# A change to a kernel

A Trainium2 kernel in Tile for eight cores. Each change is traced through the code before it is run; then its result is given, and at the end why.

## The inputs

From the reference program:

~~~python
D_MODEL = 2048
BATCH = 1
SEQ = 256
DEPTH = 2
SSD_HEADS = 32
SSD_HEAD_DIM = 64
SSD_WIDTH = SSD_HEADS * SSD_HEAD_DIM
SSD_STATE = 128
SSD_GROUPS = 4
SSD_CONV = 4
SSD_CHUNK = 128
SSD_CONV_DIM = SSD_WIDTH + 2 * SSD_GROUPS * SSD_STATE
DT_MIN = 0.001
DT_MAX = 0.1
SB_HEADS = 16
SB_HEAD_DIM = 128
SB_WIDTH = SB_HEADS * SB_HEAD_DIM
SB_BLOCK = 128
IN_DIM = SSD_WIDTH + SSD_CONV_DIM + SSD_HEADS + 3 * SB_WIDTH
MIX_WIDTH = SSD_WIDTH + SB_WIDTH
POOL_WINDOWS = (2, 4, 8, 16)
POOL_GROUP = D_MODEL // len(POOL_WINDOWS)
D_FF = 4 * D_MODEL
EPS = 1e-6
kernel_name = 'hybrid_ssd_stickbreak_pool_trunk'
_drawn_inputs = setup_float32
def setup_float32(seed: int = 0) -> dict:
    key = jax.random.key(0)
    ks = jax.random.split(key, 20)
    ne = (DEPTH + 1) // 2
    no = DEPTH // 2
    f32 = jnp.float32
    def normal(k, shape, s):
        return jax.random.normal(k, shape, f32) * s
    def gain(k, shape):
        return 1.0 + 0.02 * jax.random.normal(k, shape, f32)
    dt0 = jnp.exp(jax.random.uniform(ks[5], (ne, SSD_HEADS), f32, math.log(DT_MIN), math.log(DT_MAX)))
    return {
        'x': normal(ks[0], (BATCH, SEQ, D_MODEL), 1.0),
        'hyb_norm': gain(ks[1], (ne, D_MODEL)),
        'hyb_w_in': normal(ks[2], (ne, D_MODEL, IN_DIM), D_MODEL ** -0.5),
        'ssd_conv_w': normal(ks[3], (ne, SSD_CONV, SSD_CONV_DIM), SSD_CONV ** -0.5),
        'ssd_conv_b': normal(ks[4], (ne, SSD_CONV_DIM), 0.02),
        'ssd_dt_bias': dt0 + jnp.log(-jnp.expm1(-dt0)),
        'ssd_a_log': jnp.log(jax.random.uniform(ks[6], (ne, SSD_HEADS), f32, 1.0, 16.0)),
        'ssd_d': 1.0 + 0.1 * jax.random.normal(ks[7], (ne, SSD_HEADS), f32),
        'ssd_out_norm': gain(ks[8], (ne, SSD_WIDTH)),
        'sb_q_norm': gain(ks[9], (ne, SB_HEAD_DIM)),
        'sb_k_norm': gain(ks[10], (ne, SB_HEAD_DIM)),
        'hyb_w_out': normal(ks[11], (ne, MIX_WIDTH, D_MODEL), MIX_WIDTH ** -0.5),
        'pool_norm': gain(ks[12], (no, D_MODEL)),
        'pool_w': normal(ks[13], (no, len(POOL_WINDOWS), POOL_GROUP, POOL_GROUP), POOL_GROUP ** -0.5),
        'pool_b': normal(ks[14], (no, D_MODEL), 0.02),
        'pool_scale': gain(ks[15], (no, D_MODEL)),
        'mlp_norm': gain(ks[16], (DEPTH, D_MODEL)),
        'mlp_w_up': normal(ks[17], (DEPTH, D_MODEL, D_FF), D_MODEL ** -0.5),
        'mlp_w_down': normal(ks[18], (DEPTH, D_FF, D_MODEL), D_FF ** -0.5),
    }
def setup_float32(seed=0):
    import zlib
    import numpy as np
    out = dict(_drawn_inputs(seed))
    spreads = {}
    factors = {'ssd_conv_b': 3.349,
     'ssd_out_norm': 4.717,
     'sb_q_norm': 8.0,
     'sb_k_norm': 21.883,
     'pool_norm': 19.87,
     'pool_b': 15.188,
     'pool_scale': 17.9,
     'mlp_norm': 2.772}
    for name, (base, spread) in spreads.items():
        noise = np.random.default_rng([zlib.crc32(name.encode()), seed]).standard_normal(out[name].shape)
        drawn = base * np.exp(spread * noise) if base else spread * noise
        out[name] = __import__('jax').numpy.asarray(drawn.astype(out[name].dtype))
    for name, factor in factors.items():
        out[name] = (out[name] * factor).astype(out[name].dtype)
    return out
def setup_inputs():
    return {k: jnp.asarray(v).astype(jnp.bfloat16) for k, v in setup_float32(0).items()}
~~~

## The kernel

This version passes the check below. Lines that stand in the diff are not repeated here, as marked.

~~~python
import ml_dtypes
import numpy as np
from concourse import bass, mybir
ALL = ("core_a", "core_b", "hbm")
GR = [list(range(8))]
BF = mybir.dt.bfloat16
F32 = mybir.dt.float32
# ... lines 8 to 13 stand in the diff
        "mlp_norm": (None, ALL),
        "pool_norm": (None, ALL),
        "pool_b": (None, ALL),
        "pool_scale": (None, ALL),
        "ssd_out_norm": (None, ALL),
        "ssd_dt_bias": (None, ALL),
        "ssd_a_log": (None, ALL),
        "ssd_d": (None, ALL),
        "pool_w": (None, ("core_a", "core_b"), None, "hbm"),
        "mlp_w_up": (None, None, ALL),
        "mlp_w_down": (None, ALL, None),
    }
def const_tables():
    i = np.arange(128)
    ident = np.eye(128)
    uinc = (i[:, None] <= i[None, :]) * 1.0
    ustr = (i[:, None] < i[None, :]) * 1.0
    lstr = (i[:, None] > i[None, :]) * 1.0
    ones = np.ones((128, 128))
    c = np.concatenate([ident, uinc, ones, uinc, ustr, lstr], axis=1)
    pool = np.zeros((4, 128, 3, 128))
    for g, win in enumerate((2, 4, 8, 16)):
        t, tp = i[:, None], i[None, :]
        band = (t <= tp) & (t > tp - win)
        pool[g, :, 0, :] = band / np.minimum(tp + 1, win) - ident
        pool[g, :, 1, :] = band / win - ident
        pool[g, :, 2, :] = ((t - 128) > tp - win) / win
    pair = np.zeros((4, 128, 8))
    for g in range(4):
        pair[g, :, 2 * g : 2 * g + 2] = 1.0
    b = ml_dtypes.bfloat16
    return c.astype(b), pool.reshape(4, 128, 384).astype(b), pair.astype(b)
def kernel(tc, ins, outs):
    nc = tc.nc
    V, S, G, T = nc.vector, nc.scalar, nc.gpsimd, nc.tensor
    cst_np, pool_np, pair_np = const_tables()
    cst_d = nc.inline_tensor(cst_np, name="cst_tab")
    pool_d = nc.inline_tensor(pool_np, name="pool_tab")
    pair_d = nc.inline_tensor(pair_np, name="pair_tab")
    import contextlib
    with contextlib.ExitStack() as es:
# ... lines 55 to 70 stand in the diff
            nc.sync.dma_start(out=xt[h][:], in_=x[0, h * 128 : (h + 1) * 128, :])
        ident, uinc, ones = cst[:, 0:128], cst[:, 128:256], cst[:, 256:384]
        mask3 = cst[:, 128:512]
# ... lines 74 to 79 stand in the diff
            return w_in[0, :, bass.ds(idx * n + base, n)].rearrange("(k p) c -> p k c", p=128)
        w_xbc = wp.tile([128, 16, 512], BF, name="w_xbc")
        w_vz = wp.tile([128, 16, 516], BF, name="w_vz")
        w_vdt, w_z = w_vz[:, :, 0:260], w_vz[:, :, 260:516]
        w_qk = wp.tile([128, 16, 512], BF, name="w_qk")
        for kq in range(2):
            ks = slice(kq * 8, kq * 8 + 8)
            nc.sync.dma_start(out=w_xbc[:, ks, 0:256], in_=wcols(sp, 2048, 256)[:, ks, :])
            nc.sync.dma_start(out=w_xbc[:, ks, 256:384], in_=wcols(sp, 4096, 128, 2)[:, ks, :])
            nc.sync.dma_start(out=w_xbc[:, ks, 384:512], in_=wcols(sp, 4608, 128, 2)[:, ks, :])
        nc.sync.dma_start(out=w_vdt[:, :, 256:260], in_=wcols(sp, 5120, 4))
        nc.sync.dma_start(out=w_vdt[:, :, 0:256], in_=wcols(sp, 9248, 256))
        nc.sync.dma_start(out=w_z, in_=wcols(sp, 0, 256))
        nc.sync.dma_start(out=w_qk[:, :, 0:256], in_=wcols(sp, 5152, 256))
# ... lines 94 to 100 stand in the diff
        rowld(8, 4, cw[0, :, bass.ds((ap_ // 2) * 128 + 2048, 128)])
        rowld(12, 4, cw[0, :, bass.ds((ap_ // 2) * 128 + 2560, 128)])
        rowld(16, 2, rows2(cb[0, bass.ds(ap_ * 256, 256)]))
        rowld(18, 1, rows2(cb[0, bass.ds((ap_ // 2) * 128 + 2048, 128)]))
        rowld(19, 1, rows2(cb[0, bass.ds((ap_ // 2) * 128 + 2560, 128)]))
        rowld(20, 2, rows2(ins["ssd_out_norm"][0, :]))
        rowld(22, 1, rows2(ins["sb_q_norm"][0, :]))
        rowld(23, 1, rows2(ins["sb_k_norm"][0, :]))
# ... lines 109 to 156 stand in the diff
        def rsqrt_(out, in_, scale, eps):
            V.tensor_scalar(out=out, in0=in_, scalar1=scale, scalar2=eps, op0=OP.mult, op1=OP.add)
# ... lines 159 to 172 stand in the diff
                    T.transpose(tr[:, j, :], xt[h][:, k * 128 : (k + 1) * 128], ident)
                V.tensor_tensor(
                    out=hT[:, q * 8 : q * 8 + 8, h * 128 : (h + 1) * 128],
                    in0=tr[:],
# ... lines 177 to 192 stand in the diff
                o = dst_ps[:, h * 128 : (h + 1) * 128]
                T.matmul(o, lhsT=ones, rhs=hi[:], start=True, stop=False)
# ... lines 195 to 225 stand in the diff
                for k in range(kq * 8, kq * 8 + 8):
                    T.matmul(
                        pb[b][:], lhsT=w_xbc[:, k, b * 128 : b * 128 + 128], rhs=hT[:, k, :],
                        start=(k == 0), stop=(k == 15),
                    )
# ... lines 231 to 237 stand in the diff
                op0=OP.mult, op1=OP.add,
            )
            for tap in range(3):
                V.scalar_tensor_tensor(
                    out=acc[:], in0=xp[:, b, 1 + tap : 257 + tap], scalar=vc[:, w0 + tap : w0 + tap + 1], in1=acc[:],
# ... lines 243 to 250 stand in the diff
                T.matmul(
                    pv[:], lhsT=hT[:, k, h * 128 : h * 128 + 128], rhs=w_vdt[:, k, :], start=(k == 0), stop=(k == 15)
                )
            V.scalar_tensor_tensor(
# ... lines 255 to 263 stand in the diff
        V.scalar_tensor_tensor(out=dt[:], in0=dtr[:], scalar=0.0, in1=dta[:], op0=OP.max, op1=OP.add)
# ... lines 265 to 278 stand in the diff
                if sb == lb:
                    T.matmul(sg[:, h, :], lhsT=Lh[:, sb, h, :], rhs=uinc, start=True, stop=True)
                else:
                    T.matmul(sg[:, h, :], lhsT=Lh[:, 0, h, :], rhs=ones, start=True, stop=False)
                    T.matmul(sg[:, h, :], lhsT=Dh[:, h, :], rhs=uinc, start=False, stop=True)
            S.activation(out=E[:, i, :], in_=sg[:].rearrange("p a b -> p (a b)"), func=ACT.Exp)
# ... lines 285 to 299 stand in the diff
                T.transpose(xtp[:, b, :], xc[:, b, c * 128 : c * 128 + 128], ident)
            V.tensor_tensor(
                out=xdt[:, c, :].rearrange("p (a b) -> p a b", a=4),
                in0=xtp[:].rearrange("p a (q b) -> p (a q) b", q=2),
# ... lines 304 to 315 stand in the diff
        for h in range(4):
            b, q = h // 2, (h % 2) * 64
            hs = slice(h * 64, h * 64 + 64)
# ... lines 319 to 328 stand in the diff
            V.tensor_tensor(out=gT[:, b, :], in0=t1[:], in1=zs[:, b, :], op=OP.mult)
            S.activation(out=gsq[:, b, :], in_=gT[:, b, :], func=ACT.Square)
        gss_ps = ps_ms.tile([128, 2], F32, name="ms")
        for c in range(2):
            for b in range(2):
                T.matmul(
# ... lines 335 to 341 stand in the diff
                (r,) = cc.sems
                inc = cc.remote_dma_broadcast_einops(dst, src, remote_sem=r, repeat=pat)
                cc.wait_inc(r, inc, acquire=[dst])
        def reduce_cols(dst, src):
            with tc.collective(replica_groups=GR, shared_outs=[dst], shared_ins=[src], sems=1) as cc:
# ... lines 347 to 378 stand in the diff
                )
            V.tensor_scalar(
# ... lines 381 to 387 stand in the diff
            )
            qtp = ps_ms.tile([128, 4, 128], BF, name="ms")
            for i in range(4):
                T.transpose(qtp[:, i, :], qh[:, i, :], ident)
            for i in range(2):
                V.tensor_scalar(
                    out=qkT[:, 2 * i : 2 * i + 2, h * 128 : h * 128 + 128], in0=qtp[:, 2 * i : 2 * i + 2, :],
                    scalar1=qn[:, i : i + 1], scalar2=None, op0=OP.mult,
                )
        for a in range(2):
# ... lines 398 to 414 stand in the diff
            T.matmul(bt[:, 128:256], lhsT=lstr, rhs=s[:, 128:256], start=True, stop=False)
# ... lines 416 to 446 stand in the diff
        def send_norm(tag, h, xb, gcol):
# ... lines 448 to 493 stand in the diff
                for n in range(4):
                    for k in range(2 * kk, 2 * kk + 2):
                        T.matmul(
# ... lines 497 to 534 stand in the diff
                T.matmul(yp2[:], lhsT=mtab[:, 256:384], rhs=zb[0][:], start=False, stop=True)
            x3[h] = ct(f"x3_{h}", [128, 256], F32)
# ... lines 537 to 553 stand in the diff
~~~

## The check

Each version is built for the chip and then run in the instruction-level simulator with its race detector on. The run must end, and the outputs must be finite and agree with the reference within bounds. A version can fail by a data race, a semaphore race, a deadlock, NaN or inf, wrong values, a read of memory that it has not written, or a refusal by the build. The simulator fills memory that was never written with NaN and refuses most reads of bytes that still belong to an earlier tile. Tile gives a tile its slot at its first write; tiles of one tag take their slots in the order in which the code first writes them, while other ready work may be reordered; a deadlock over slots is found when the kernel is built.

## Change 1, to the kernel above

~~~diff
--- before.py
+++ after.py
@@ -8,6 +8,7 @@
 ACT = mybir.ActivationFunctionType
 OP = mybir.AluOpType
 EPS = 1e-6
+SYNC = mybir.DependencyInfo(mybir.DependencyClass.Sync, mybir.DependencyReason.DATA)
 D = 2048
 def input_shard_spec():
     return {
@@ -55,16 +56,22 @@
         wp = es.enter_context(tc.tile_pool(name="wp", bufs=1))
         cp = es.enter_context(tc.tile_pool(name="cp", bufs=1))
         tp = es.enter_context(tc.tile_pool(name="tp", bufs=2))
+        mx_es = contextlib.ExitStack()
+        mp = mx_es.enter_context(tc.tile_pool(name="mp", bufs=1))
+        mt = mx_es.enter_context(tc.tile_pool(name="mt", bufs=2))
         ps_dn = es.enter_context(tc.psum_pool(name="ps_dn", bufs=4))
         ps_up = es.enter_context(tc.psum_pool(name="ps_up", bufs=2))
         ps_ms = es.enter_context(tc.psum_pool(name="ps_ms", bufs=2))
+        S.preload_act_table_set("natural_log_exp_and_others")
+        def mc(name, shape, dt):
+            return mp.tile(shape, dt, name=name)
         def ct(name, shape, dt):
             return cp.tile(shape, dt, name=name)
         x = ins["x"]
-        xt = [ct(f"xt{h}", [128, D], BF) for h in range(2)]
+        xt = [tp.tile([128, D], BF, name="allx_m") for h in range(2)]
         cst = ct("cst", [128, 768], BF)
-        rows_h = ct("rows_h", [16, 128], BF)
-        rows_s = ct("rows_s", [30, 128], BF)
+        rows_h = mc("rows_h", [16, 128], BF)
+        rows_s = mc("rows_s", [30, 128], BF)
         nc.scalar.dma_start(out=rows_h[:], in_=ins["hyb_norm"][0, :].rearrange("(a b) -> a b", b=128))
         nc.scalar.dma_start(out=cst[:], in_=cst_d[:, :])
         for h in range(2):
@@ -74,6 +81,7 @@
         ustr, lstr = cst[:, 512:640], cst[:, 640:768]
         sp = nc.sync.partition_id()
         ap_ = nc.scalar.partition_id()
+        gp = nc.gpsimd.partition_id()
         w_in = ins["hyb_w_in"]
         def wcols(eng_pid, base, n, div=1):
             idx = eng_pid if div == 1 else eng_pid // div
@@ -94,7 +102,7 @@
         nc.sync.dma_start(out=w_qk[:, :, 256:512], in_=wcols(sp, 7200, 256))
         cw, cb = ins["ssd_conv_w"], ins["ssd_conv_b"]
         def rowld(r, n, ap):
-            nc.scalar.dma_start(out=rows_s[r : r + n, :], in_=ap)
+            (nc.scalar if r < 20 else nc.gpsimd).dma_start(out=rows_s[r : r + n, :], in_=ap)
         rows2 = lambda ap: ap.rearrange("(a b) -> a b", b=128)
         rowld(0, 4, cw[0, :, bass.ds(ap_ * 256, 128)])
         rowld(4, 4, cw[0, :, bass.ds(ap_ * 256 + 128, 128)])
@@ -109,48 +117,52 @@
         rowld(24, 2, rows2(ins["mlp_norm"][0, :]))
         rowld(26, 2, rows2(ins["mlp_norm"][1, :]))
         rowld(28, 2, rows2(ins["pool_norm"][0, :]))
-        sml = ct("sml", [128, 12], BF)
-        nc.scalar.dma_start(out=sml[:, 0:4], in_=ins["ssd_dt_bias"][0, :].partition_broadcast(128))
-        nc.scalar.dma_start(out=sml[:, 4:8], in_=ins["ssd_a_log"][0, :].partition_broadcast(128))
-        nc.scalar.dma_start(out=sml[:, 8:12], in_=ins["ssd_d"][0, :].partition_broadcast(128))
-        pair = ct("pair", [128, 8], BF)
-        nc.scalar.dma_start(out=pair[:], in_=pair_d[bass.ds(ap_ // 2, 1), :, :].rearrange("a p s -> (a p) s"))
+        sml = mc("sml", [128, 12], BF)
+        nc.gpsimd.dma_start(out=sml[:, 0:4], in_=ins["ssd_dt_bias"][0, :].partition_broadcast(128))
+        nc.gpsimd.dma_start(out=sml[:, 4:8], in_=ins["ssd_a_log"][0, :].partition_broadcast(128))
+        nc.gpsimd.dma_start(out=sml[:, 8:12], in_=ins["ssd_d"][0, :].partition_broadcast(128))
+        pair = mc("pair", [128, 8], BF)
+        nc.gpsimd.dma_start(out=pair[:], in_=pair_d[bass.ds(gp // 2, 1), :, :].rearrange("a p s -> (a p) s"))
+        hist = []
+        wdeps = {"n": 4, "after": None}
+        def wload(out, in_):
+            d = nc.sync.dma_start(out=out, in_=in_)
+            if len(hist) >= wdeps["n"]:
+                tc.add_manual_dep(d.ins, hist[-wdeps["n"]].ins.name, SYNC, reason="few in flight")
+            if wdeps["after"] is not None:
+                tc.add_manual_dep(d.ins, wdeps["after"].ins.name, SYNC, reason="behind the exchange")
+                wdeps["after"] = None
+            hist.append(d)
         w_out = wp.tile([128, 4, D], BF, name="w_out")
         wo = ins["hyb_w_out"]
-        nc.sync.dma_start(
-            out=w_out[:, 0:2, :], in_=wo[0, bass.ds(sp * 256, 256), :].rearrange("(k p) c -> p k c", p=128)
-        )
-        nc.sync.dma_start(
-            out=w_out[:, 2:4, :], in_=wo[0, bass.ds(sp * 256 + 2048, 256), :].rearrange("(k p) c -> p k c", p=128)
-        )
+        for k in range(2):
+            src = wo[0, bass.ds(sp * 256 + 2048 * k, 256), :].rearrange("(k p) c -> p k c", p=128)
+            for j in range(2):
+                wload(w_out[:, 2 * k + j, :], src[:, j, :])
         xo = ct("xo", [128, 2, 256], BF)
-        nc.sync.dma_start(out=xo[:], in_=x[0, :, bass.ds(sp * 256, 256)].rearrange("(h p) c -> p h c", p=128))
-        w_up = [None, None]
-        w_dn = [None, None]
-        def load_up(layer, names):
+        wload(xo[:], x[0, :, bass.ds(sp * 256, 256)].rearrange("(h p) c -> p h c", p=128))
+        w_up, w_dn = [[None] * 2, [None] * 2], [[None] * 2, [None] * 2]
+        def load_up(layer, q, pool, name):
             src = ins["mlp_w_up"][layer].rearrange("(k p) c -> p k c", p=128)
-            ts = []
-            for q in range(2):
-                t = wp.tile([128, 16, 512], BF, name=names[q])
-                nc.sync.dma_start(out=t[:], in_=src[:, :, q * 512 : q * 512 + 512])
-                ts.append(t)
-            return ts
-        def load_dn(layer, names):
+            w_up[layer][q] = t = pool.tile([128, 16, 512], BF, name=name)
+            for k in range(0, 16, 2):
+                wload(t[:, k : k + 2, :], src[:, k : k + 2, q * 512 : q * 512 + 512])
+        def load_dn(layer, q, pool, name):
             src = ins["mlp_w_down"][layer].rearrange("(k p) c -> p k c", p=128)
-            ts = []
-            for q in range(2):
-                t = wp.tile([128, 4, D], BF, name=names[q])
-                nc.sync.dma_start(out=t[:], in_=src[:, q * 4 : q * 4 + 4, :])
-                ts.append(t)
-            return ts
-        w_up[0] = load_up(0, ("w_up0a", "w_up0b"))
+            w_dn[layer][q] = t = pool.tile([128, 4, D], BF, name=name)
+            for k in range(4):
+                for n in range(2):
+                    wload(t[:, k, n * 1024 : n * 1024 + 1024], src[:, q * 4 + k, n * 1024 : n * 1024 + 1024])
+        load_up(0, 0, wp, "w_up0a")
+        load_up(0, 1, wp, "w_up0b")
         w_pl = wp.tile([128, 4, 256], BF, name="w_pl")
-        nc.sync.dma_start(out=w_pl[:], in_=ins["pool_w"][0, 0].rearrange("(k p) c -> p k c", p=128))
+        wload(w_pl[:], ins["pool_w"][0, 0].rearrange("(k p) c -> p k c", p=128))
         mtab = ct("mtab", [128, 384], BF)
-        nc.sync.dma_start(out=mtab[:], in_=pool_d[bass.ds(sp // 2, 1), :, :].rearrange("a p s -> (a p) s"))
+        wload(mtab[:], pool_d[bass.ds(sp // 2, 1), :, :].rearrange("a p s -> (a p) s"))
         plb = ct("plb", [128, 2, 256], BF)
-        nc.sync.dma_start(out=plb[:, 0, :], in_=ins["pool_b"][0, :].partition_broadcast(128))
-        nc.sync.dma_start(out=plb[:, 1, :], in_=ins["pool_scale"][0, :].partition_broadcast(128))
+        wload(plb[:, 0, :], ins["pool_b"][0, :].partition_broadcast(128))
+        wload(plb[:, 1, :], ins["pool_scale"][0, :].partition_broadcast(128))
+        load_dn(0, 0, wp, "w_xbc")
         def inv_sqrt(out, in_):
             S.activation(out=out, in_=in_, func=ACT.Ln)
             S.activation(out=out, in_=out, func=ACT.Exp, scale=-0.5)
@@ -159,14 +171,14 @@
             inv_sqrt(out, out)
         g_ps = ps_ms.tile([128, 16], BF, name="ms")
         T.transpose(g_ps[:], rows_h[:], ident[0:16, 0:16])
-        g_h = ct("g_h", [128, 16], F32)
+        g_h = mc("g_h", [128, 16], F32)
         V.tensor_copy(g_h[:], g_ps[:])
-        hT = ct("hT", [128, 16, 256], BF)
-        ss0 = ct("ss0", [128, 2], F32)
+        hT = mc("hT", [128, 16, 256], BF)
+        ss0 = mc("ss0", [128, 2], F32)
         junk = ct("junk", [128, 256], BF)
         junk2 = tp.tile([128, 8, 256], BF, name="po")
-        for h in range(2):
-            for q in range(2):
+        for q in range(2):
+            for h in range(2):
                 tr = ps_dn.tile([128, 8, 128], BF, name="dn")
                 for j in range(8):
                     k = q * 8 + j
@@ -177,16 +189,17 @@
                     in1=g_h[:, q * 8 : q * 8 + 8].unsqueeze(2).to_broadcast([128, 8, 128]),
                     op=OP.mult,
                 )
+        for h in range(2):
             S.activation(out=junk2[:].rearrange("p a b -> p (a b)"), in_=xt[h][:], func=ACT.Square, accum_out=ss0[:, h : h + 1])
-        rx = ct("rx", [128, 2], F32)
+        rx = mc("rx", [128, 2], F32)
         rsqrt_(rx[:], ss0[:], 1.0 / D, EPS)
-        epsx = ct("epsx", [128, 2], F32)
+        epsx = mc("epsx", [128, 2], F32)
         V.tensor_scalar(out=epsx[:], in0=ss0[:], scalar1=EPS / D, scalar2=EPS * EPS, op0=OP.mult, op1=OP.add)
         def row_bcast(dst_ps, col):
             for h in range(2):
-                hi = tp.tile([128, 128], BF, name="dg_hi")
-                lo = tp.tile([128, 128], BF, name="dg_lo")
-                df = tp.tile([128, 128], F32, name="dg_f")
+                hi = mt.tile([128, 128], BF, name="dg_hi")
+                lo = mt.tile([128, 128], BF, name="dg_lo")
+                df = mt.tile([128, 128], F32, name="dg_f")
                 V.tensor_scalar(out=df[:], in0=ident, scalar1=col[:, h : h + 1], scalar2=None, op0=OP.mult)
                 V.tensor_copy(hi[:], df[:])
                 V.tensor_sub(lo[:], df[:], hi[:])
@@ -195,31 +208,32 @@
                 T.matmul(o, lhsT=ones, rhs=lo[:], start=False, stop=True)
         rxb_ps = ps_ms.tile([128, 256], F32, name="ms")
         row_bcast(rxb_ps, rx)
-        rxb = ct("rxb", [128, 256], F32)
+        rxb = mc("rxb", [128, 256], F32)
         S.copy(rxb[:], rxb_ps[:])
         vr_ps = ps_ms.tile([128, 30], BF, name="ms")
         T.transpose(vr_ps[:], rows_s[:], ident[0:30, 0:30])
         vc = ct("vc", [128, 30], F32)
         V.tensor_copy(vc[:], vr_ps[:])
-        smf = ct("smf", [128, 12], F32)
+        smf = mc("smf", [128, 12], F32)
         V.tensor_copy(smf[:], sml[:])
-        dcol = ct("dcol", [128, 2], F32)
+        dcol = mc("dcol", [128, 2], F32)
         for b in range(2):
             for q in range(2):
                 V.tensor_copy(dcol[q * 64 : q * 64 + 64, b : b + 1], smf[q * 64 : q * 64 + 64, 8 + 2 * b + q : 9 + 2 * b + q])
-        nega = ct("nega", [128, 4], F32)
+        nega = mc("nega", [128, 4], F32)
         S.activation(out=nega[:], in_=smf[:, 4:8], func=ACT.Exp)
-        pair_f = ct("pair_f", [128, 8], F32)
+        pair_f = mc("pair_f", [128, 8], F32)
         V.tensor_copy(pair_f[:], pair[:])
         def silu(dst, src_f32, n, tag):
-            e = tp.tile([128, n], F32, name="e_" + tag)
+            e = mt.tile([128, n], F32, name="e_" + tag)
+            V.tensor_scalar(out=src_f32, in0=src_f32, scalar1=-80.0, scalar2=None, op0=OP.max)
             S.activation(out=e[:], in_=src_f32, func=ACT.Exp, scale=-1.0)
-            V.tensor_scalar(out=e[:], in0=e[:], scalar1=1.0, scalar2=None, op0=OP.add)
-            V.reciprocal(e[:], e[:])
+            S.activation(out=e[:], in_=e[:], func=ACT.Ln, bias=1.0)
+            S.activation(out=e[:], in_=e[:], func=ACT.Exp, scale=-1.0)
             V.tensor_tensor(out=dst, in0=e[:], in1=src_f32, op=OP.mult)
-        xp = ct("xp", [128, 4, 260], BF)
+        xp = mc("xp", [128, 4, 260], BF)
         V.memset(xp[:, :, 0:4], 0.0)
-        xc = ct("xc", [128, 4, 256], BF)
+        xc = mc("xc", [128, 4, 256], BF)
         pb = [ps_dn.tile([128, 256], F32, name="dn") for _ in range(4)]
         for kq in range(2):
             for b in range(4):
@@ -231,7 +245,7 @@
         wcol = {0: 0, 1: 4, 2: 8, 3: 12}
         for b in (2, 3, 0, 1):
             V.tensor_tensor(out=xp[:, b, 4:260], in0=pb[b][:], in1=rxb[:], op=OP.mult)
-            acc = tp.tile([128, 256], F32, name="cacc")
+            acc = mt.tile([128, 256], F32, name="cacc")
             w0 = wcol[b]
             V.tensor_scalar(
                 out=acc[:], in0=xp[:, b, 4:260], scalar1=vc[:, w0 + 3 : w0 + 4], scalar2=vc[:, 16 + b : 17 + b],
@@ -243,8 +257,8 @@
                     op0=OP.mult, op1=OP.add,
                 )
             silu(xc[:, b, :], acc[:], 256, "c")
-        vb = ct("vb", [128, 2, 256], BF)
-        dtr = ct("dtr", [128, 2, 4], F32)
+        vb = mc("vb", [128, 2, 256], BF)
+        dtr = mc("dtr", [128, 2, 4], F32)
         for h in range(2):
             pv = ps_up.tile([128, 260], F32, name="up")
             for k in range(16):
@@ -255,9 +269,9 @@
                 out=dtr[:, h, :], in0=pv[:, 256:260], scalar=rx[:, h : h + 1], in1=smf[:, 0:4], op0=OP.mult, op1=OP.add
             )
             S.activation(out=vb[:, h, :], in_=pv[:, 0:256], func=ACT.Copy, scale=rx[:, h : h + 1])
-        dta = ct("dta", [128, 2, 4], F32)
-        dt = ct("dt", [128, 2, 4], F32)
-        da = ct("da", [128, 2, 4], F32)
+        dta = mc("dta", [128, 2, 4], F32)
+        dt = mc("dt", [128, 2, 4], F32)
+        da = mc("da", [128, 2, 4], F32)
         S.activation(out=dta[:], in_=dtr[:], func=ACT.Abs)
         S.activation(out=dta[:], in_=dta[:], func=ACT.Exp, scale=-1.0)
         S.activation(out=dta[:], in_=dta[:], func=ACT.Ln, bias=1.0)
@@ -265,14 +279,14 @@
         V.scalar_tensor_tensor(
             out=da[:], in0=dt[:], scalar=-1.0, in1=nega[:].unsqueeze(1).to_broadcast([128, 2, 4]), op0=OP.mult, op1=OP.mult
         )
-        Lh = ct("Lh", [128, 2, 4, 128], BF)
-        Dh = ct("Dh", [128, 4, 128], BF)
+        Lh = mc("Lh", [128, 2, 4, 128], BF)
+        Dh = mc("Dh", [128, 4, 128], BF)
         for c in range(2):
             for h in range(4):
                 V.tensor_scalar(out=Lh[:, c, h, :], in0=lstr, scalar1=da[:, c, h : h + 1], scalar2=None, op0=OP.mult)
         for h in range(4):
             V.tensor_scalar(out=Dh[:, h, :], in0=ones, scalar1=da[:, 1, h : h + 1], scalar2=None, op0=OP.mult)
-        E = ct("E", [128, 3, 512], BF)
+        E = mc("E", [128, 3, 512], BF)
         for i, (sb, lb) in enumerate(((0, 0), (0, 1), (1, 1))):
             sg = ps_ms.tile([128, 4, 128], F32, name="ms")
             for h in range(4):
@@ -285,15 +299,15 @@
         cbp = ps_ms.tile([128, 3, 128], F32, name="ms")
         T.matmul(cbp[:, 0:2, :].rearrange("p a b -> p (a b)"), lhsT=xc[:, 2, 0:128], rhs=xc[:, 3, :], start=True, stop=True)
         T.matmul(cbp[:, 2, :], lhsT=xc[:, 2, 128:256], rhs=xc[:, 3, 128:256], start=True, stop=True)
-        cbm = ct("cbm", [128, 3, 128], BF)
+        cbm = mc("cbm", [128, 3, 128], BF)
         V.tensor_tensor(out=cbm[:].rearrange("p a b -> p (a b)"), in0=cbp[:].rearrange("p a b -> p (a b)"), in1=mask3, op=OP.mult)
-        W = ct("W", [128, 3, 4, 128], BF)
+        W = mc("W", [128, 3, 4, 128], BF)
         for i in range(3):
             V.tensor_tensor(
                 out=W[:, i, :, :], in0=E[:, i, :].rearrange("p (a b) -> p a b", a=4),
                 in1=cbm[:, i, :].unsqueeze(1).to_broadcast([128, 4, 128]), op=OP.mult,
             )
-        xdt = ct("xdt", [128, 2, 256], BF)
+        xdt = mc("xdt", [128, 2, 256], BF)
         for c in range(2):
             xtp = ps_ms.tile([128, 2, 128], BF, name="ms")
             for b in range(2):
@@ -304,12 +318,12 @@
                 in1=dt[:, c, :].unsqueeze(2).to_broadcast([128, 4, 64]),
                 op=OP.mult,
             )
-        zs = ct("zs", [128, 2, 256], BF)
+        zs = mc("zs", [128, 2, 256], BF)
         for b in range(2):
             pz = ps_dn.tile([128, 256], F32, name="dn")
             for k in range(16):
                 T.matmul(pz[:], lhsT=w_z[:, k, b * 128 : b * 128 + 128], rhs=hT[:, k, :], start=(k == 0), stop=(k == 15))
-            zr = tp.tile([128, 256], F32, name="zr")
+            zr = mt.tile([128, 256], F32, name="cacc")
             V.tensor_tensor(out=zr[:], in0=pz[:], in1=rxb[:], op=OP.mult)
             silu(zs[:, b, :], zr[:], 256, "c")
         yp = ps_dn.tile([128, 2, 256], F32, name="dn")
@@ -319,10 +333,10 @@
             T.matmul(yp[q : q + 64, b, 0:128], lhsT=xdt[:, 0, hs], rhs=W[:, 0, h, :], start=True, stop=True)
             T.matmul(yp[q : q + 64, b, 128:256], lhsT=xdt[:, 0, hs], rhs=W[:, 1, h, :], start=True, stop=False)
             T.matmul(yp[q : q + 64, b, 128:256], lhsT=xdt[:, 1, hs], rhs=W[:, 2, h, :], start=False, stop=True)
-        gT = ct("gT", [128, 2, 256], BF)
-        gsq = ct("gsq", [128, 2, 256], BF)
+        gT = mc("gT", [128, 2, 256], BF)
+        gsq = mc("gsq", [128, 2, 256], BF)
         for b in range(2):
-            t1 = tp.tile([128, 256], F32, name="cacc")
+            t1 = mt.tile([128, 256], F32, name="cacc")
             V.scalar_tensor_tensor(
                 out=t1[:], in0=xc[:, b, :], scalar=dcol[:, b : b + 1], in1=yp[:, b, :], op0=OP.mult, op1=OP.add
             )
@@ -335,7 +349,7 @@
                     gss_ps[:, c : c + 1], lhsT=gsq[:, b, c * 128 : c * 128 + 128], rhs=ones[:, 0:1],
                     start=(b == 0), stop=(b == 1),
                 )
-        gss = ct("gss", [128, 2], F32)
+        gss = mc("gss", [128, 2], F32)
         V.tensor_copy(gss[:], gss_ps[:])
         def gather(dst, src, pat="R p f -> S p R f"):
             with tc.collective(replica_groups=GR, shared_outs=[dst], sems=1) as cc:
@@ -347,32 +361,18 @@
                 (r,) = cc.sems
                 inc = cc.remote_dma_broadcast_einops(dst, src, remote_sem=r, reduce="R p S f -> S p f", op=OP.add)
                 cc.wait_inc(r, inc, acquire=[dst], acquire_for_writing=[src])
-        gsa = ct("gsa", [128, 8, 2], F32)
+        mT = ct("mT", [128, 4, 256], BF)
+        gsa = mc("gsa", [128, 8, 2], F32)
         gather(gsa[:], gss[:])
-        gsm = ct("gsm", [128, 2, 8], F32)
-        V.tensor_tensor(
-            out=gsm[:], in0=gsa[:].rearrange("p s h -> p h s"), in1=pair_f[:].unsqueeze(1).to_broadcast([128, 2, 8]),
-            op=OP.mult,
-        )
-        gr = ct("gr", [128, 2], F32)
-        V.reduce_sum(out=gr[:], in_=gsm[:], axis=mybir.AxisListType.X)
-        rsqrt_(gr[:], gr[:], 1.0 / 512, EPS)
-        grb_ps = ps_ms.tile([128, 256], F32, name="ms")
-        row_bcast(grb_ps, gr)
-        mT = ct("mT", [128, 4, 256], BF)
-        for b in range(2):
-            V.scalar_tensor_tensor(
-                out=mT[:, b, :], in0=gT[:, b, :], scalar=vc[:, 20 + b : 21 + b], in1=grb_ps[:], op0=OP.mult, op1=OP.mult
-            )
-        qn = ct("qn", [128, 2], F32)
+        qn = mc("qn", [128, 2], F32)
         V.tensor_scalar(out=qn[:, 0:1], in0=vc[:, 22:23], scalar1=128 ** -0.5, scalar2=None, op0=OP.mult)
         V.tensor_copy(qn[:, 1:2], vc[:, 23:24])
-        qkT = ct("qkT", [128, 4, 256], BF)
+        qkT = mc("qkT", [128, 4, 256], BF)
         for h in range(2):
             pq = ps_up.tile([128, 512], F32, name="up")
             for k in range(16):
                 T.matmul(pq[:], lhsT=hT[:, k, h * 128 : h * 128 + 128], rhs=w_qk[:, k, :], start=(k == 0), stop=(k == 15))
-            qs = tp.tile([128, 4], F32, name="qs")
+            qs = mt.tile([128, 4], F32, name="qs")
             for i in range(4):
                 S.activation(
                     out=junk[:, 0:128], in_=pq[:, i * 128 : i * 128 + 128], func=ACT.Square, accum_out=qs[:, i : i + 1]
@@ -381,7 +381,7 @@
                 out=qs[:], in0=qs[:], scalar1=1.0 / 128, scalar2=epsx[:, h : h + 1], op0=OP.mult, op1=OP.add
             )
             inv_sqrt(qs[:], qs[:])
-            qh = tp.tile([128, 4, 128], BF, name="qh")
+            qh = mt.tile([128, 4, 128], BF, name="qh")
             V.tensor_tensor(
                 out=qh[:], in0=pq[:].rearrange("p (a b) -> p a b", a=4), in1=qs[:].unsqueeze(2).to_broadcast([128, 4, 128]),
                 op=OP.mult,
@@ -398,17 +398,15 @@
             zp = ps_dn.tile([128, 384], F32, name="dn")
             T.matmul(zp[:, 0:256], lhsT=qkT[:, 2 + a, 0:128], rhs=qkT[:, a, :], start=True, stop=True)
             T.matmul(zp[:, 256:384], lhsT=qkT[:, 2 + a, 128:256], rhs=qkT[:, a, 128:256], start=True, stop=True)
-            l = tp.tile([128, 384], F32, name="sp_l")
+            l = mt.tile([128, 384], F32, name="e_c")
             S.activation(out=l[:], in_=zp[:], func=ACT.Abs)
             S.activation(out=l[:], in_=l[:], func=ACT.Exp, scale=-1.0)
             S.activation(out=l[:], in_=l[:], func=ACT.Ln, bias=1.0)
-            s = tp.tile([128, 384], BF, name="sp_s")
+            s = mt.tile([128, 384], BF, name="sp_s")
             V.scalar_tensor_tensor(out=s[:], in0=zp[:], scalar=0.0, in1=l[:], op0=OP.max, op1=OP.add)
-            for c in (0, 2):
-                G.tensor_tensor(
-                    out=s[:, c * 128 : c * 128 + 128], in0=s[:, c * 128 : c * 128 + 128], in1=ustr, op=OP.mult
-                )
-            lb = tp.tile([128, 384], F32, name="sp_b")
+            smask = s[:].rearrange("p (a b) -> p a b", a=3)[:, 0:3:2, :]
+            V.tensor_tensor(out=smask, in0=smask, in1=ustr.unsqueeze(1).to_broadcast([128, 2, 128]), op=OP.mult)
+            lb = mt.tile([128, 384], F32, name="cacc")
             V.scalar_tensor_tensor(out=lb[:], in0=zp[:], scalar=0.0, in1=l[:], op0=OP.min, op1=OP.subtract)
             bt = ps_dn.tile([128, 384], F32, name="dn")
             T.matmul(bt[:, 0:128], lhsT=lstr, rhs=s[:, 0:128], start=True, stop=True)
@@ -416,31 +414,42 @@
             T.matmul(bt[:, 128:256], lhsT=ones, rhs=s[:, 256:384], start=False, stop=True)
             T.matmul(bt[:, 256:384], lhsT=lstr, rhs=s[:, 256:384], start=True, stop=True)
             V.tensor_sub(lb[:], lb[:], bt[:])
-            w = tp.tile([128, 384], BF, name="sp_w")
+            w = mt.tile([128, 384], BF, name="sp_w")
             S.activation(out=w[:], in_=lb[:], func=ACT.Exp)
-            for c in (0, 2):
-                G.tensor_tensor(
-                    out=w[:, c * 128 : c * 128 + 128], in0=w[:, c * 128 : c * 128 + 128], in1=ustr, op=OP.mult
-                )
+            wmask = w[:].rearrange("p (a b) -> p a b", a=3)[:, 0:3:2, :]
+            last_v = V.tensor_tensor(out=wmask, in0=wmask, in1=ustr.unsqueeze(1).to_broadcast([128, 2, 128]), op=OP.mult)
             av = ps_ms.tile([128, 256], F32, name="ms")
             T.matmul(av[:, 0:128], lhsT=vb[:, 0, a * 128 : a * 128 + 128], rhs=w[:, 0:128], start=True, stop=True)
             T.matmul(av[:, 128:256], lhsT=vb[:, 0, a * 128 : a * 128 + 128], rhs=w[:, 128:256], start=True, stop=False)
-            T.matmul(av[:, 128:256], lhsT=vb[:, 1, a * 128 : a * 128 + 128], rhs=w[:, 256:384], start=False, stop=True)
-            S.copy(mT[:, 2 + a, :], av[:])
-        w_dn[0] = load_dn(0, ("w_xbc", "w_vz"))
-        w_up[1] = load_up(1, ("w_qk", "w_out"))
-        bsc = ct("bsc", [128, 256], F32)
-        G.tensor_tensor(out=bsc[:], in0=plb[:, 0, :], in1=plb[:, 1, :], op=OP.mult)
-        rs = {}
+            last_t = T.matmul(av[:, 128:256], lhsT=vb[:, 1, a * 128 : a * 128 + 128], rhs=w[:, 256:384], start=False, stop=True)
+            last_s = S.copy(mT[:, 2 + a, :], av[:])
+        with tc.issue_after(last_v.ins), tc.issue_after(last_t.ins), tc.issue_after(last_s.ins):
+            gsm = mc("gsm", [128, 2, 8], F32)
+            V.tensor_tensor(
+                out=gsm[:], in0=gsa[:].rearrange("p s h -> p h s"), in1=pair_f[:].unsqueeze(1).to_broadcast([128, 2, 8]),
+                op=OP.mult,
+            )
+            gr = mc("gr", [128, 2], F32)
+            V.reduce_sum(out=gr[:], in_=gsm[:], axis=mybir.AxisListType.X)
+            rsqrt_(gr[:], gr[:], 1.0 / 512, EPS)
+            grb_ps = ps_ms.tile([128, 256], F32, name="ms")
+            row_bcast(grb_ps, gr)
+            for b in range(2):
+                V.scalar_tensor_tensor(
+                    out=mT[:, b, :], in0=gT[:, b, :], scalar=vc[:, 20 + b : 21 + b], in1=grb_ps[:], op0=OP.mult, op1=OP.mult
+                )
+        mx_es.close()
+        dp = es.enter_context(tc.tile_pool(name="dp", bufs=1))
+        es.enter_context(tc.manual_schedule())
         def evac_and_reduce(tag, h, banks):
             po = tp.tile([128, 8, 256], BF, name="po")
             pof = po[:].rearrange("p a b -> p (a b)")
             for n in range(4):
                 o = pof[:, n * 512 : n * 512 + 512]
                 if n % 2 == 0:
+                    V.tensor_copy(o, banks[n][:])
+                else:
                     S.copy(o, banks[n][:])
-                else:
-                    V.tensor_copy(o, banks[n][:])
             dst = ct(f"rs_{tag}{h}", [128, 256], BF)
             reduce_cols(dst[:], po[:])
             return dst
@@ -448,46 +457,56 @@
             tr = ps_ms.tile([128, 2, 128], BF, name="ms")
             for j in range(2):
                 T.transpose(tr[:, j, :], xb[:, j * 128 : j * 128 + 128], ident)
-            xg = ct(f"xg_{tag}{h}", [128, 2, 128], BF)
+            xg = ct(f"xg_{tag}{h}", [128, 258], BF)
+            S.activation(out=junk[:, 0:256], in_=xb[:], func=ACT.Square, accum_out=xg[:, 256:258].bitcast(F32))
             V.tensor_tensor(
-                out=xg[:], in0=tr[:], in1=vc[:, gcol : gcol + 2].unsqueeze(2).to_broadcast([128, 2, 128]), op=OP.mult
-            )
-            ss = ct(f"ss_{tag}{h}", [128, 1], F32)
-            S.activation(out=junk[:, 0:256], in_=xb[:], func=ACT.Square, accum_out=ss[:])
-            allx = (
-                tp.tile([128, 8, 256], BF, name="allx_p") if tag == "p" else cp.tile([128, 8, 256], BF, name=f"xt{h}")
-            )
-            gather(allx[:], xg[:].rearrange("p a b -> p (a b)"))
-            alls = ct(f"alls_{tag}{h}", [128, 8, 1], F32)
-            gather(alls[:], ss[:])
+                out=xg[:, 0:256].rearrange("p (a b) -> p a b", a=2), in0=tr[:],
+                in1=vc[:, gcol : gcol + 2].unsqueeze(2).to_broadcast([128, 2, 128]), op=OP.mult,
+            )
+            allx = tp.tile([128, 8, 258], BF, name="allx_" + ("p" if tag == "p" else "m"))
+            gather(allx[:], xg[:])
+            return allx
+        def mean_sq(tag, h, allx):
             tot = ct(f"tot_{tag}{h}", [128, 1], F32)
-            V.reduce_sum(out=tot[:], in_=alls[:].rearrange("p a b -> p (a b)"), axis=mybir.AxisListType.X)
+            V.reduce_sum(out=tot[:], in_=allx[:, :, 256:258].bitcast(F32).rearrange("p a b -> p (a b)"), axis=mybir.AxisListType.X)
             V.tensor_scalar(out=tot[:], in0=tot[:], scalar1=1.0 / D, scalar2=EPS, op0=OP.mult, op1=OP.add)
-            return allx, tot
-        def mlp(layer, h, allx):
+            return tot
+        def mlp(layer, h, allx, hooks):
+            def hook(i):
+                for fn in hooks.get(i, ()):
+                    fn()
             u = tp.tile([128, 8, 128], BF, name="u")
+            first = None
             for g in range(2):
                 pu = ps_up.tile([128, 4, 128], F32, name="up")
                 for f in range(4):
-                    c0 = f * 128
+                    hook(g * 4 + f)
                     for k in range(16):
-                        T.matmul(
-                            pu[:, f, :], lhsT=w_up[layer][g][:, k, c0 : c0 + 128],
+                        m = T.matmul(
+                            pu[:, f, :], lhsT=w_up[layer][g][:, k, f * 128 : f * 128 + 128],
                             rhs=allx[:, k // 2, (k % 2) * 128 : (k % 2) * 128 + 128], start=(k == 0), stop=(k == 15),
                         )
+                        marks.setdefault((layer, h, g * 4 + f), m)
                 r = tp.tile([128, 4, 128], BF, name="r")
                 S.activation(out=r[:], in_=pu[:], func=ACT.Relu)
                 V.tensor_tensor(out=u[:, g * 4 : g * 4 + 4, :], in0=r[:], in1=r[:], op=OP.mult)
             banks = [ps_dn.tile([128, 512], F32, name="dn") for _ in range(4)]
             for g in range(2):
                 for n in range(4):
+                    hook(8 + g * 4 + n)
                     for k in range(g * 4, g * 4 + 4):
                         T.matmul(
                             banks[n][:], lhsT=u[:, k, :], rhs=w_dn[layer][g][:, k % 4, n * 512 : n * 512 + 512],
                             start=(k == 0), stop=(k == 7),
                         )
             return banks
-        x1, al1, r1 = [None] * 2, [None] * 2, [None] * 2
+        marks = {}
+        x1, x2, x3 = [None] * 2, [None] * 2, [None] * 2
+        al1, alp, al3, tot1, tot3, red, zb = ([None] * 2 for _ in range(7))
+        bsc = ct("bsc", [128, 256], F32)
+        V.tensor_tensor(out=bsc[:], in0=plb[:, 0, :], in1=plb[:, 1, :], op=OP.mult)
+        vp = V.partition_id()
+        own = V.snap((vp // 2) * 2)
         for h in range(2):
             banks = [ps_dn.tile([128, 512], F32, name="dn") for _ in range(4)]
             for kk in range(2):
@@ -497,38 +516,37 @@
                             banks[n][:], lhsT=mT[:, k, h * 128 : h * 128 + 128], rhs=w_out[:, k, n * 512 : n * 512 + 512],
                             start=(k == 0), stop=(k == 3),
                         )
-            red = evac_and_reduce("a", h, banks)
+            red[h] = evac_and_reduce("a", h, banks)
+        def after_mixer(h):
             xb = ct(f"x1b{h}", [128, 256], BF)
-            V.tensor_add(xb[:], xo[:, h, :], red[:])
+            V.tensor_add(xb[:], xo[:, h, :], red[h][:])
+            al1[h] = send_norm("a", h, xb, 24)
             x1[h] = ct(f"x1_{h}", [128, 256], F32)
-            G.tensor_add(x1[h][:], xo[:, h, :], red[:])
-            al1[h], r1[h] = send_norm("a", h, xb, 24)
-        x2, x3, alp, rp, al3, r3 = ([None] * 2 for _ in range(6))
-        zb = [None] * 2
-        for h in range(2):
-            banks = mlp(0, h, al1[h])
-            red = evac_and_reduce("b", h, banks)
+            V.tensor_add(x1[h][:], xo[:, h, :], red[h][:])
+        def after_mlp0(h):
             ri = ct(f"ri1_{h}", [128, 1], F32)
-            V.reciprocal(ri[:], r1[h][:])
+            V.reciprocal(ri[:], tot1[h][:])
             xb = ct(f"x2b{h}", [128, 256], BF)
-            V.scalar_tensor_tensor(out=xb[:], in0=red[:], scalar=ri[:], in1=x1[h][:], op0=OP.mult, op1=OP.add)
+            V.scalar_tensor_tensor(out=xb[:], in0=red[h][:], scalar=ri[:], in1=x1[h][:], op0=OP.mult, op1=OP.add)
+            alp[h] = send_norm("p", h, xb, 28)
             x2[h] = ct(f"x2_{h}", [128, 256], F32)
-            V.scalar_tensor_tensor(out=x2[h][:], in0=red[:], scalar=ri[:], in1=x1[h][:], op0=OP.mult, op1=OP.add)
-            G.tensor_add(x2[h][:], x2[h][:], bsc[:])
-            alp[h], rp[h] = send_norm("p", h, xb, 28)
-            vp = V.partition_id() if h == 0 else vp
+            V.scalar_tensor_tensor(out=x2[h][:], in0=red[h][:], scalar=ri[:], in1=x1[h][:], op0=OP.mult, op1=OP.add)
+            V.tensor_add(x2[h][:], x2[h][:], bsc[:])
+        zps = [None] * 2
+        def pool_z(h):
             xg = ct(f"xgrp{h}", [128, 2, 256], BF)
-            V.tensor_copy(xg[:], alp[h][:, bass.ds((vp // 2) * 2, 2), :])
-            rr = ct(f"rr{h}", [128, 1], F32)
-            inv_sqrt(rr[:], rp[h][:])
-            zp = ps_ms.tile([128, 256], F32, name="ms")
+            V.tensor_copy(xg[:], alp[h][:, bass.ds(own, 2), 0:256])
+            rr = mean_sq("p", h, alp[h])
+            inv_sqrt(rr[:], rr[:])
+            zps[h] = ps_ms.tile([128, 256], F32, name="ms")
             for k in range(4):
                 T.matmul(
-                    zp[:], lhsT=xg[:, k // 2, (k % 2) * 128 : (k % 2) * 128 + 128], rhs=w_pl[:, k, :],
+                    zps[h][:], lhsT=xg[:, k // 2, (k % 2) * 128 : (k % 2) * 128 + 128], rhs=w_pl[:, k, :],
                     start=(k == 0), stop=(k == 3),
                 )
             zb[h] = ct(f"zb{h}", [128, 256], BF)
-            V.tensor_scalar(out=zb[h][:], in0=zp[:], scalar1=rr[:], scalar2=None, op0=OP.mult)
+            V.tensor_scalar(out=zb[h][:], in0=zps[h][:], scalar1=rr[:], scalar2=None, op0=OP.mult)
+        def pool_y(h):
             yp2 = ps_ms.tile([128, 256], F32, name="ms")
             T.matmul(yp2[:], lhsT=mtab[:, h * 128 : h * 128 + 128], rhs=zb[h][:], start=True, stop=(h == 0))
             if h == 1:
@@ -537,17 +555,41 @@
             V.tensor_tensor(out=x3[h][:], in0=yp2[:], in1=plb[:, 1, :], op=OP.mult)
             xb3 = ct(f"x3b{h}", [128, 256], BF)
             V.tensor_add(xb3[:], x3[h][:], x2[h][:])
-            G.tensor_add(x3[h][:], x3[h][:], x2[h][:])
-            al3[h], r3[h] = send_norm("c", h, xb3, 26)
-        for h in range(2):
-            if h == 0:
-                w_dn[1] = load_dn(1, ("w_up0a", "w_up0b"))
-            banks = mlp(1, h, al3[h])
-            red = evac_and_reduce("d", h, banks)
+            V.tensor_add(x3[h][:], x3[h][:], x2[h][:])
+            x3b[h] = xb3
+        x3b = [None] * 2
+        def pool_send(h):
+            al3[h] = send_norm("c", h, x3b[h], 26)
+        def gate(key):
+            wdeps["after"] = marks[key]
+        def w2():
+            gate((0, 0, 3))
+            wdeps["n"] = 3
+            load_dn(0, 1, wp, "w_vz")
+            load_up(1, 0, wp, "w_qk")
+            load_dn(1, 0, dp, "w_dn1a")
+            load_up(1, 1, wp, "w_out")
+            load_dn(1, 1, dp, "w_dn1b")
+        after_mixer(0)
+        banks = mlp(0, 0, al1[0], {1: [lambda: after_mixer(1)], 4: [w2]})
+        red[0] = evac_and_reduce("b", 0, banks)
+        tot1[0] = mean_sq("a", 0, al1[0])
+        chain = lambda h: {5: [lambda: after_mlp0(h)], 9: [lambda: pool_z(h)], 10: [lambda: pool_y(h)], 11: [lambda: pool_send(h)]}
+        banks = mlp(0, 1, al1[1], chain(0))
+        red[1] = evac_and_reduce("b", 1, banks)
+        tot1[1] = mean_sq("a", 1, al1[1])
+        banks = mlp(1, 0, al3[0], chain(1))
+        def finish(h):
             ri = ct(f"ri3_{h}", [128, 1], F32)
-            V.reciprocal(ri[:], r3[h][:])
+            V.reciprocal(ri[:], tot3[h][:])
             x4 = ct(f"x4_{h}", [128, 256], BF)
-            V.scalar_tensor_tensor(out=x4[:], in0=red[:], scalar=ri[:], in1=x3[h][:], op0=OP.mult, op1=OP.add)
+            V.scalar_tensor_tensor(out=x4[:], in0=red[h][:], scalar=ri[:], in1=x3[h][:], op0=OP.mult, op1=OP.add)
             fin = tp.tile([128, 8, 256], BF, name="allx_p")
             gather(fin[:], x4[:])
             nc.sync.dma_start(out=outs[0][0, h * 128 : (h + 1) * 128, :], in_=fin[:].rearrange("p a b -> p (a b)"))
+        red[0] = evac_and_reduce("d", 0, banks)
+        tot3[0] = mean_sq("c", 0, al3[0])
+        banks = mlp(1, 1, al3[1], {8: [lambda: finish(0)]})
+        red[1] = evac_and_reduce("d", 1, banks)
+        tot3[1] = mean_sq("c", 1, al3[1])
+        finish(1)
~~~

### Trace

1. The hunks in order.
- `SYNC` dependency constant.
- Pools `mp` and `mt` join `wp`, `cp`, `tp`; an activation-table preload; `xt` becomes two `tp` tiles of tag `allx_m`; `rows_h` and `rows_s` move to `mp`.
- `gp`; row loads with r >= 20, `sml` and `pair` move to the gpsimd queue.
- `wload` chains weight loads; `w_dn[0][0]` takes tag `w_xbc` early.
- Transposes go q-outer; many tiles move to `mp`/`mt`; `silu` uses Exp/Ln/Exp with a clamp.
- `zr`, `l`, `lb` share tags `cacc`/`e_c`.
- Masks move from G to V; the `gsa` consumer moves behind attention under `issue_after`.
- `mx_es.close()`, pool `dp`, `manual_schedule`.
- `send_norm` packs the sum of squares into columns 256:258; one gather replaces two.
- The MLP gets hooks; the trunk is re-pipelined.

2. Row loads. `(nc.scalar if r < 20 else nc.gpsimd)`: rows 20 to 29 use `rows2(ins[...])` with no register, so no scalar-engine register crosses queues. `pair` now uses `gp // 2`, with `gp = nc.gpsimd.partition_id()`. All are bf16 to bf16, with no cast. Closed.

3. Early reuse of `w_xbc`. `load_dn(0, 0, wp, "w_xbc")` is traced before `T.matmul(pb[b][:], lhsT=w_xbc[...]` and the tag has one slot. Can the load overwrite, or wait for ever? The old tile is written first, by the sync loads, and the release of a tile depends on all its accessors, the later `pb` matmuls included. Those need `hT`, `w_xbc` and `xt`, none of which needs `w_dn[0][0]`. Manual edges point only backwards: `hist[-4]` is an earlier load. This part precedes `manual_schedule`, so ready work may pass the blocked load. No cycle.

4. Tag `allx_m`, two slots. First writes: `xt[0]`, `xt[1]`, `al1[0]`, `al1[1]`, `al3[0]`, `al3[1]`. `al1[0]` needs the transposes and Square of `xt[0]`, long past. `al3[0]` is sent at hook 11 of `mlp(0, 1)`; the readers of `al1[0]` are `mlp(0, 0)` and `tot1[0] = mean_sq("a", 0, al1[0])`, both earlier in code. `al3[1]` comes at hook 11 of `mlp(1, 0)`, after `mlp(0, 1)` and `tot1[1]`. Tag `allx_p`: `alp[0]`, `alp[1]`, `fin` 0, `fin` 1; `alp[0]` is last read in `pool_z(0)`, before `finish(0)`. No slot waits on a later instruction.

5. Hooks against names. `mlp(0,0)`: hook 1 runs `after_mixer(1)`, with `red[1]` from the mixer. Hook 4 runs `w2`, whose `gate((0, 0, 3))` reads `marks`; f=3 of g=0 has stored its first matmul already. `mlp(0,1)`: hook 5 uses `red[0]` and `tot1[0]`, both set just before; 9 sets `zb[0]`, 10 sets `x3b[0]`, 11 sets `al3[0]`, before the call `mlp(1, 0, al3[0], ...)` evaluates it. In `mlp(1,0)` `chain(1)` reads `red[1]` from "b", not yet replaced by "d"; `pool_y(1)` reads `zb[0]` and `zb[1]`. `finish(0)` at hook 8 of the last call has "d" `red[0]` and `tot3[0]`. Each lambda binds its own `h`. Closed.

6. The late weights. `w_dn[0][1]` sits on `w_vz` and is first read at g=1 of the down loop of `mlp(0,0)`. Its first DMA waits on the f=3 matmul, earlier in the PE stream; its slot waits on the `w_vdt` and `w_z` matmuls of the mixer. `w_qk` and `w_out` are likewise last read before `mlp(0,0)`. `n = 3` makes later loads wait on `hist[-3]`, again earlier. The final output DMA follows them on sync. The PE never waits on a load that waits on a later matmul.

7. PSUM slots in program order. `ps_ms` has two: each `tr`, `zps[h]` and `yp2` is read by V inside its own hook. `ps_dn` has four: each `banks` set is evacuated by `evac_and_reduce` before the next MLP writes its own. `ps_up` alternates g=0, g=1, each read by the Relu. Closed.

8. `mp` and `mt` after closing. Later code uses `vc`, `cst`, `mtab`, `plb`, `junk`, `mT` (all `cp`) and `tp` tiles. `silu` and `row_bcast` are not called again. The `dp` tiles of 16,384 bytes overlay `mp`/`mt` space, written by DMAs that Tile must order after the old accessors. `gsa` takes remote writes, but `gsm` waits for them before the pool closes.

9. Space, in bytes per partition. `wp`: 5 × 16,384 + 16,512 + 2,048 = 100,480. `tp`: 8,256 + 8,256 + 8,192 + 4,096 + 2,048 = 30,848. `cp` is about 28,500, `mp` about 31,500, `mt` about 13,400. The sum, about 204,700, is under the usable space of about 208 KiB that the Trainium skill's SBUF page gives. With `dp` (32,768) in place of `mp`/`mt` it is smaller. The margin is near 8 KB; how the builder places late `cp` tiles is not shown.

10. Packed gather. `accum_out=xg[:, 256:258].bitcast(F32)` starts at byte 512; in `allx` the field lies at 516·R + 512, for R=7 4,124, a multiple of 4. This meets the element-alignment rule of the SBUF page. ScalarE writes 256:258 and V writes 0:256, so all 258 columns exist before the gather. In `mean_sq` the view is [128, 8, 1] with step 129 fp32; merging `(a b)` with b=1 keeps one stride. Could fp32 low halves look like bf16 NaN? The copy keeps dtype and every arithmetic reader takes 0:256 or the fp32 view, so no arithmetic sees them as bf16. Closed, with a little doubt left about view handling.

11. Masks. `[:, 0:3:2, :]` picks blocks 0 and 2, the ones the old loop took; `ustr.unsqueeze(1)` broadcasts over both. All operands are in SBUF and start at partition 0. V reads one PSUM operand at most in the neighbouring instructions: `zp` with `l`, `bt` with `lb`.

12. `silu`. After the clamp at -80, Exp gives at most about 5.5e34, finite in fp32. Ln(1+e) then Exp(-·) equals 1/(1+e). The clamp changes x only where silu is essentially 0. `src_f32` is `acc` or `zr`, both SBUF fp32 and not read again. Values hold. Exp, Ln, Abs, Square, Copy and Relu are the functions in use; the table-set page has exp and ln in the preloaded set, with the cheap functions as filler in every set.

13. Shared tags `cacc` and `e_c`. Order of `cacc`: four `acc`, two `zr`, two `t1`, two `lb`. `t1` needs `yp`, which does not need attention; `lb` follows. `e_c`: `silu` six times, then `l` twice. No earlier tile needs a later one.

14. `issue_after`. The `gsa` consumers queue behind `last_v`, `last_t`, `last_s`; none of those needs `mT[:, 0:2]` or `grb_ps`. The first mixer matmuls read `mT[:, 0:2]` and wait for the norm. No loop.

15. Weighing. No certain fault is found. The riskiest new access is the DMA into the new tile of tag `w_xbc` traced ahead of the old tile's readers; the release depending on all accessors closes it, and the `pb` matmuls do not depend on the load. Remaining doubt lies in the packed fp32 views and the manual order. The forecast is a pass.

Verdict before the run: it passes the check (chance of passing: 73 in 100).

### Result

The version produced NaN or inf.

~~~text
concourse.bass_interp.WorkerFailure: Worker process crashed during simulation: 3 (exit code 1), 4 (exit code 1), 5 (exit code 1), 6 (exit code 1), 8 (exit code 1)
Worker 3 raised bass_rust.NonfiniteError: xg_a0_834 has 1 nan elements, 0.0030281007751937986%
(The other workers' errors are in this exception's `raised`, and on stderr.)
~~~

## Trying a fix

Step 10 asks about fp32 low halves and closes the question too early. `xg_a0_834` is the [128, 258] bf16 tile of `send_norm("a", 0, ...)`, and one of its 33,024 elements is the 0.00302810... percent printed for worker 3. Workers 4, 5, 6 and 8 also crashed; their messages are not printed. `accum_out=xg[:, 256:258].bitcast(F32)` leaves a sum's upper half in column 256 or 257 and its low mantissa bits in the other. Those bits are arbitrary, so about one in 256 has an all-ones bf16 exponent, and 128 partitions make a hit common. `gather(allx[:], xg[:])` then handles all 258 columns as bf16. A repair has to make both extra columns real finite bf16 values and keep the single gather. A rounded sum and its bf16 remainder do that, as `hi` and `lo` do in `row_bcast`. `mean_sq` carries the same view and must add the two parts.

~~~diff
--- before.py
+++ after.py
@@ -459,5 +459,8 @@
                 T.transpose(tr[:, j, :], xb[:, j * 128 : j * 128 + 128], ident)
             xg = ct(f"xg_{tag}{h}", [128, 258], BF)
-            S.activation(out=junk[:, 0:256], in_=xb[:], func=ACT.Square, accum_out=xg[:, 256:258].bitcast(F32))
+            ss = ct(f"ss_{tag}{h}", [128, 1], F32)
+            S.activation(out=junk[:, 0:256], in_=xb[:], func=ACT.Square, accum_out=ss[:])
+            V.tensor_copy(xg[:, 256:257], ss[:])
+            V.tensor_sub(xg[:, 257:258], ss[:], xg[:, 256:257])
             V.tensor_tensor(
                 out=xg[:, 0:256].rearrange("p (a b) -> p a b", a=2), in0=tr[:],
@@ -469,5 +472,7 @@
         def mean_sq(tag, h, allx):
             tot = ct(f"tot_{tag}{h}", [128, 1], F32)
-            V.reduce_sum(out=tot[:], in_=allx[:, :, 256:258].bitcast(F32).rearrange("p a b -> p (a b)"), axis=mybir.AxisListType.X)
+            alls = ct(f"alls_{tag}{h}", [128, 8], F32)
+            V.reduce_sum(out=alls[:], in_=allx[:, :, 256:258], axis=mybir.AxisListType.X)
+            V.reduce_sum(out=tot[:], in_=alls[:], axis=mybir.AxisListType.X)
             V.tensor_scalar(out=tot[:], in0=tot[:], scalar1=1.0 / D, scalar2=EPS, op0=OP.mult, op1=OP.add)
             return tot
~~~

Every element sent is now a rounded finite number, and the two parts keep about 16 significant bits of each sum, ample for a mean square. The two reductions run over the innermost axis, as the one into `gr` does. Twelve tiny `cp` tiles add a few hundred bytes to a margin near 8 KB. VectorE waits only for an earlier Square, so no cycle appears. The remaining risk is a second fault in the collectives or reused slots that the crash hid. Chance of passing: 77 in 100.

The patched version passed the check.

The run confirms that two finite bf16 columns, added up again in `mean_sq`, end the refusal with one gather kept; the patched version was not run on a chip. The patch only quiets the check: the unpatched code only moves the packed words as bf16 and does its arithmetic on them as fp32, so there was no wrong value on a chip to cure. It gives up the fp32 form of the sum and adds instructions. "A repair has to make both extra columns real finite bf16 values" is too strong: fp32 words sent as fp32, as `gather(alls[:], ss[:])` once did, are finite too.

## Why change 1 failed

The rule that decides is that the finiteness check applies to elements as their dtype reads them, data that is only moved included. It comes from the message, read with the bf16 views in `gather(allx[:], xg[:])`. Before the change each sum travelled in its own F32 tile.

The objection is the simulator's alone. By the Trainium skill's DMA page a cast is a transfer whose source and destination dtypes differ, and here both are bf16, so the words should arrive unchanged on a chip; every arithmetic reader takes columns 0:256 or the fp32 view.

The trace in hindsight. Step 10 asked the right question, "Could fp32 low halves look like bf16 NaN?", and closed it with "no arithmetic sees them as bf16". It assumed without checking that the finiteness test covers arithmetic readers only. The check's own words list "NaN or inf" as a failure, with no exemption for a copied buffer. Counting over six gathers on eight cores gives 6,144 low halves and, at one chance in 256, some 24 hits: failure was nearly certain, not "a little doubt left about view handling".

Step 15 carried that doubt forward but ranked the reuse of tag `w_xbc` as the riskiest access. The step 9 totals for `wp` and `tp` stand when recounted, and the passing run of the patched version showed no second fault.

To carry over. When a change packs fp32 words into a bf16 tile, list every instruction that takes the packed columns through the bf16 view, copies and remote sends included, and estimate how often a low half forms a bf16 NaN or infinity: the simulator's finiteness check can fail on it although the bytes are only moved.
